# A change to a kernel

A Trainium2 kernel in raw Bass. Each change is traced through the code before it is run; then its result is given, and at the end why.

## The inputs

From the reference program:

~~~python
D_MODEL = 1024
BATCH = 1
SEQ = 512
DEPTH = 1
HG_HEADS = 4
HG_KDIM = 128
HG_VDIM = 128
HG_KWIDTH = HG_HEADS * HG_KDIM
HG_WIDTH = HG_HEADS * HG_VDIM
DA_HEADS = 4
DA_HEAD_DIM = 64
DA_WIDTH = DA_HEADS * 2 * DA_HEAD_DIM
MIX_WIDTH = HG_WIDTH + DA_WIDTH
IN_SIZES = (HG_KWIDTH, HG_KWIDTH, HG_WIDTH, HG_WIDTH, DA_WIDTH, DA_WIDTH, DA_WIDTH)
IN_WIDTH = sum(IN_SIZES)
D_FF = -(-8 * D_MODEL // (3 * 256)) * 256
CHUNK = 64
Q_BLOCK = 128
EPS = 1e-6
N_MOD = 6
HEAD_DIM = 64
NSA_HEADS = 8
NSA_KV_GROUPS = 2
NSA_REP = NSA_HEADS // NSA_KV_GROUPS
SB_HEADS = 8
CMP_BLOCK = 32
CMP_STRIDE = 16
CMP_HIDDEN = 2 * HEAD_DIM
SEL_BLOCK = 64
SEL_TOPK = 8
WINDOW = 512
SEL_Q_CHUNK = 64
D_FF_2 = -(-8 * D_MODEL // (3 * 256)) * 256
RMS_EPS = 1e-6
NEG_INF = -1e30
FORCE_PRIORITY = 1e4
ATTN_SCALE = 1.0 / math.sqrt(HEAD_DIM)
NSA_Q_DIM = NSA_HEADS * HEAD_DIM
NSA_KV_DIM = 6 * NSA_KV_GROUPS * HEAD_DIM
NSA_GATE_DIM = 3 * NSA_HEADS
SB_QKV_DIM = 3 * SB_HEADS * HEAD_DIM
def setup_inputs(seed=0):
    out = dict(first_inputs(seed))
    for name, value in second_inputs(seed + 1).items():
        if name != "x":
            out[name + "_2"] = value
    return out
def setup_inputs(seed=0):
    import zlib
    import numpy as np
    out = dict(_drawn_inputs(seed))
    spreads = {}
    factors = {'b_ada': 4.121,
     'norm1_w': 7.383,
     'hgrn_gnorm_w': 8.0,
     'diff_lambda_q1': 4.001,
     'diff_lambda_k1': 64.0,
     'diff_lambda_q2': 64.0,
     'diff_subln_w': 64.0,
     'norm2_w': 8.0,
     'cmp_pos_k_2': 200.0,
     'cmp_pos_v_2': 23.843,
     'diff_lambda_k2': 8.0}
    for name, (base, spread) in spreads.items():
        noise = np.random.default_rng([zlib.crc32(name.encode()), seed]).standard_normal(out[name].shape)
        drawn = base * np.exp(spread * noise) if base else spread * noise
        out[name] = __import__('jax').numpy.asarray(drawn.astype(out[name].dtype))
    for name, factor in factors.items():
        out[name] = (out[name] * factor).astype(out[name].dtype)
    return out
~~~

## The kernel

This version passes the check below. Parts that the changes do not touch are left out, as marked.

~~~python
from contextlib import ExitStack
import concourse.bass as bass
from concourse import mybir
F32 = mybir.dt.float32
F32R = mybir.dt.float32r
I32 = mybir.dt.int32
ALU = mybir.AluOpType
ACT = mybir.ActivationFunctionType
AX_X = mybir.AxisListType.X
ds = bass.ds
P = 128
T = 512
# ... lines 13 to 34 left out
U1, H1, Y1 = 1, 1, 1
# ... lines 36 to 38 left out
def plan():
    order = [
        Phase("in1", 4, 2, 2, 0), Phase("a1", 7, 2, 2, 0), Phase("da1", 1, 6, 6, 0),
# ... lines 42 to 48 left out
        ph.u0, ph.a0, ph.d0 = u, a, d
        u, a, d = u + ph.iters * ph.units, a + ph.iters * ph.act, d + ph.iters * ph.dve
    return {ph.name: ph for ph in order}, u
def build(nc, t_in, out):
    PH, UNITS = plan()
    ctx = ExitStack()
    with ctx:
# ... lines 56 to 69 left out
        wraw = at("wraw", [P, 2, KT * P])
        wh = at("wh", [P, 2, KT * P], F32R)
        wl = at("wl", [P, 2, KT * P], F32R)
# ... lines 73 to 201 left out
        w_in = [sem("w_in0"), sem("w_in1")]
        w_hi, w_split = sem("w_hi"), sem("w_split")
        unit_done = sem("unit_done")
# ... lines 205 to 242 left out
        W = {n: wview(n) for n in ("w_in", "w_out", "w_ffn_gate", "w_ffn_up", "w_ffn_down", "w_in_2",
# ... lines 244 to 247 left out
        def unit_source(name, i, c, snap):
            def ds(first, n):
                return bass.ds(first if isinstance(first, int) else snap(first), n)
            if name in TILES:
                tile = TILES[name][i * PH[name].units + c]
                return W["w_in"][:, :, tile * P:(tile + 1) * P], KT, P
# ... lines 254 to 294 left out
        RIDE = {"in1": [(i, i + 1, 0, 8) for i in range(4)],
                "a1": [(i, i + 1, 0, 12) for i in range(6)] + [(6, 7, None, 0)],
                "ff1": [(0, 2, 0, 22), (2, 22, 1, -2)], "down1": [(0, 4, 1, 20)]}
        MOD0 = {"in1": 8, "a1": 12, "ff1": 22, "down1": 44}
        TILES = {"in1": [4, 0, 5, 6, 7, 8, 1, 9], "a1": [2, 10, 3, 11, 16, 20, 12, 13, 14, 15, 24, 17, 21, 25],
# ... lines 300 to 304 left out
        A1_UNITS, SLOTS = len(TILES["a1"]), 8 * HEADS1
# ... lines 306 to 309 left out
        SPLIT_AT = {slot_of(KT * n - 1) + 1 if n else 0: n for n in range(A1_UNITS)}
# ... lines 311 to 341 left out
        def _(sp):
            def load_unit(ph, i, c):
# ... lines 344 to 346 left out
                dst = wraw[:, slot, 0:nk * P].rearrange("p (k f) -> p k f", k=nk)[:, :, 0:n]
                if not (isinstance(u, int) and u < 2):
                    sp.wait_ge(w_split, u - 1)
                sp.dma_start(dst, src).then_inc(w_in[slot], 16)
# ... lines 351 to 403 left out
            gemm("a1")
# ... lines 405 to 548 left out
        def _(pe):
            def passes(bank, slot, nk, rh, rl, k0, first, last, tiles=None):
                for k in range(nk):
                    if tiles is not None:
                        pe.wait_ge(tiles[0], tiles[1] + k + 1)
                    a = wh[:, slot, k * P:(k + 1) * P]
                    b = wl[:, slot, k * P:(k + 1) * P]
# ... lines 556 to 558 left out
                mm.then_inc(unit_done, 1)
            def passes_both(banks, slots, rh, rl, n_before, before_tile=None):
                for k in range(KT):
# ... lines 562 to 564 left out
                    for bank, slot in zip(banks, slots):
                        a = wh[:, slot, k * P:(k + 1) * P]
                        b = wl[:, slot, k * P:(k + 1) * P]
# ... lines 568 to 570 left out
                        if k == KT - 1:
                            mm.then_inc(unit_done, 1)
            def take(ph, i, c):
                pe.wait_ge(w_split, i * ph.units + (ph.u0 + c + 1))
# ... lines 575 to 693 left out
            nc.tensor.transpose(B[6][:, 0:P], v1[:], ident[:]).then_inc(unit_done, U1)
# ... lines 695 to 711 left out
            def a1_slot(p):
                ph = PH["a1"]
                for n, k in (divmod(x, KT) for x in range(SLOT_END[p - 1] if p else 0, SLOT_END[p])):
# ... lines 715 to 718 left out
                    a = wh[:, slot, k * P:(k + 1) * P]
                    nc.tensor.matmul(bank[:], a, uh[:, k, :], start=(k == 0), stop=False)
                    nc.tensor.matmul(bank[:], a, ul[:, k, :], start=False, stop=False)
                    mm = nc.tensor.matmul(bank[:], wl[:, slot, k * P:(k + 1) * P], uh[:, k, :], start=False,
                                          stop=(k == KT - 1))
                    if k == KT - 1:
                        mm.then_inc(unit_done, 1)
# ... lines 726 to 832 left out
            def fill1(m, second):
# ... lines 834 to 846 left out
                for k, p in (divmod(x, 3) for x in (range(cut, m1) if second else range(m0, cut))):
                    mm = nc.tensor.matmul(B[1][:], (wl if p == 2 else wh)[:, slot, k * P:(k + 1) * P],
                                          (rl if p == 1 else rh)[:, k, :], start=(k == 0 and p == 0),
                                          stop=(3 * k + p == end - 1))
                if second and m1 == end:
                    mm.then_inc(unit_done, 1)
# ... lines 853 to 961 left out
            def fill(m, second):
# ... lines 963 to 971 left out
                for k, p in (divmod(x, 3) for x in (range(cut, m1) if second else range(m0, cut))):
                    mm = nc.tensor.matmul(B[1][:], (wl if p == 2 else wh)[:, slot, k * P:(k + 1) * P],
                                          (ul if p == 1 else uh)[:, k, :], start=(k == 0 and p == 0),
                                          stop=(k == KT - 1 and p == 2))
                if second and m1 == 3 * KT:
                    mm.then_inc(unit_done, 1)
# ... lines 978 to 1089 left out
        def _(act):
# ... lines 1091 to 1115 left out
            def drain(name, dst, col0, func, part=None):
                ph = PH[name]
                def body(i, m, chunk):
                    for c in range(2):
                        act.wait_ge(unit_done, i * 2 + (ph.u0 + c + 1) + U1)
                        A(dst[:, ds(i * 2 + (col0 + c), 1), :].rearrange("p a t -> p (a t)"),
                          B[(ph.u0 + c) % 2][:], func).then_inc(drain_a, 1)
                    if m is not None:
                        mod_drain(m, chunk, i + MOD0[name])
                over(act, name, body, part=part)
            def residual_squares(name, k, scale=None):
                ph = PH[name]
                for t in range(KT):
                    act.wait_ge(drain_v, ph.d0 + t + 1)
                    square(k, t, SQ_ROOT if scale is None else scale[:, t:t + 1])
                    if scale is not None:
                        raw_square(t)
                    if name in RIDE and t % 2:
                        mod_drain(1, RIDE[name][0][3] + t // 2, t // 2 + MOD0[name])
            def final_squares(k):
                ph = PH["down2"]
                for t in range(KT):
                    act.wait_ge(drain_v, ph.d0 + t + 1)
                    square(k, t)
                    if t < KT - 1:
                        if t >= 2:
                            act.wait_ge(o_t, t - 1)
                        A(resw[:, t % 2], res[:, t, :], ACT.Copy, scale=vt2[:, NORM_F + t:NORM_F + t + 1]).then_inc(o_n, 1)
                    if t:
                        act.wait_ge(o_t, t)
                        A(outb[:, :, (t - 1) * P:t * P], B[2 + (t - 1) % 2][:].rearrange("p (j f) -> p j f", j=NT),
                          ACT.Copy).then_inc(o_c, 1)
            def ffn(name, base):
                ph = PH[name]
                def body(i, m, chunk):
                    act.wait_ge(unit_done, i * 2 + (ph.u0 + 1) + U1)
                    A(sg[:, 0], B[0][:], ACT.Silu).then_inc(drain_a, 1)
                    act.wait_ge(h_ok, i + (base + H1 + 1))
                    A(hh[:, ds(i, 1), :].rearrange("p a t -> p (a t)"), hf[:, 0], ACT.Copy).then_inc(hh_ok, 1)
                    if m is not None:
                        mod_drain(m, chunk, i + MOD0[name])
                over(act, name, body)
            act.wait_ge(ct_in, 32)
            A(sc_c[:], ct[:], ACT.Silu).then_inc(setup_a, 1)
            nc.scalar.preload_act_table(ACT.Sqrt)
            act.wait_ge(const_ok, 5)
            for j in range(NT):
                act.wait_ge(x_in[j], 16)
                if j:
                    act.wait_ge(x_ms, j)
                A(tn[:, 0:2], xin[:, j, :].rearrange("p (a f) -> p a f", a=2), ACT.Square, scale=SQ_ROOT,
                  accum_out=xms[:, j:j + 1]).then_inc(x_ms, 1)
            act.wait_ge(x_ms, NT)
            A(std, xms, ACT.Sqrt, bias=epst).then_inc(x_std, 1)
            act.wait_ge(n_col, 1)
            for j in range(NT):
                A(xn[:, j, :], xin[:, j, :], ACT.Copy, scale=rcol[:, j:j + 1]).then_inc(x_norm, 1)
            for k in range(KT):
                act.wait_ge(y_turned, k + 1)
                A(yt[:, k, :], B[k % 4][:], ACT.Copy).then_inc(y_kept, 1)
            act.wait_ge(vecT, 1)
            A(vt1[:], B[6][:, 0:P], ACT.Copy)
            A(vt2[:], B[6][:, P:2 * P], ACT.Copy).then_inc(vecT_out, 1)
            act.wait_ge(y_kept, KT)
            for g_, (a, b) in enumerate(PAIRS):
                act.wait_ge(gain0_ok, g_ + 1)
                for t in range(a, b):
                    if t >= 4:
                        act.wait_ge(n_ul, t - 3)
                    A(tn[:, t % 4], yt[:, t, :], ACT.Identity, bias=mod1[:, t:t + 1], scale=gain[:, 0, t:t + 1])
                    A(uh[:, t, :], yt[:, t, :], ACT.Identity, bias=mod1[:, t:t + 1],
                      scale=gain[:, 0, t:t + 1]).then_inc(n_uh, 1)
            def a1_drain(n):
                ph = PH["a1"]
                act.wait_ge(unit_done, ph.u0 + n + 1 + U1)
                A(p1[:, TILES["a1"][n], :], B[(ph.u0 + n) % 2][:], ACT.Copy).then_inc(drain_a, 1)
            def log_decay(h):
                act.wait_ge(g_k, h + 1)
                A(ff[:], ff[:], ACT.Ln).then_inc(g_ln, 1)
            def exp_level(h, lv):
                act.wait_ge(g_x, 9 * h + lv + 1)
                if lv < 7:
                    m = LEVELS[lv]
                    xv = xx[:, lv % 2].rearrange("p (n c) -> p n c", c=2 * m)
                    A(xv[:, :, m:2 * m], xv[:, :, m:2 * m], ACT.Exp)
                    A(xv[:, :, 0:m], xv[:, :, 0:m], ACT.Exp, scale=-1.0).then_inc(g_e, 1)
# ... lines 1202 to 1208 stand in the diff
                    mod_drain(0, MOD_AT[p], MOD_AT[p], B[3])
            for n, tile in enumerate(TILES["in1"]):
                act.wait_ge(unit_done, PH["in1"].u0 + n + 1 + U1)
                A(p1[:, tile, :], B[(PH["in1"].u0 + n) % 2][:],
                  ACT.Sigmoid if 4 <= tile < 8 else ACT.Copy).then_inc(drain_a, 1)
                if n % 2 and n < 8:
                    mod_drain(0, 8 + n // 2, 8 + n // 2)
                if n == 1:
                    act.wait_ge(setup_v, 5)
                    A(lsc[:, 4:12], lsc[:, 4:12], ACT.Exp)
                    A(lsc[:, 20:22], lsc[:, 20:22], ACT.Exp).then_inc(setup_a, 1)
                if n == 5:
                    log_decay(0)
                if n == 6:
                    exp_level(0, 0)
            for h in range(HEADS1):
# ... lines 1225 to 1230 stand in the diff
                exp_level(h, 8)
                if h + 1 < HEADS1:
                    log_decay(h + 1)
                act.wait_ge(g_turn, 2 * h + 2)
                A(kht[:], B[3][:], ACT.Copy).then_inc(g_turned, 1)
                if h + 1 < HEADS1:
                    exp_level(h + 1, 0)
                else:
                    a1_drain(A1_UNITS - 1)
                    for n in range(HEADS1):
                        A(p1[:, 12 + n, :], p1[:, 12 + n, :], ACT.Silu).then_inc(silu_ok, 1)
                act.wait_ge(g_o, h + 1)
                A(p1[:, 8 + h, :], B[2][:], ACT.Copy)
                for c in range(NT):
                    if h or c:
                        act.wait_ge(ss_ok, 4 * h + c)
                    mm = A(junk[:, 0:P], B[2][:, c * P:(c + 1) * P], ACT.Square,
                           scale=SQ_SCALE, accum_out=ssh[:, 4 * h + c:4 * h + c + 1])
                    mm.then_inc(ss_ok, 1)
            nc.scalar.preload_act_table(ACT.Sqrt)
            act.wait_ge(rs_ok, 2)
            A(rsh[:, 0:16], ssh[:, 0:16], ACT.Sqrt, bias=epst, scale=SQ_BACK / P).then_inc(rs_ok, 1)
            def da_exps(m):
                i = m % NT
                act.wait_ge(m_ok, m + 1)
                for ab in range(2):
                    c = 2 * i + ab
                    z = z1[2 * (m % 3) + ab][:, 0:ZLEN[i]]
                    A(z, z, ACT.Exp, bias=nmx[:, c:c + 1], scale=SCALE,
                      accum_out=sums[:, c:c + 1]).then_inc(e_ok, 1)
            def da_taken(m):
                i = m % NT
                act.wait_ge(t_ok, m + 1)
                if m >= 2:
                    act.wait_ge(pv_ok, m - 1)
                A(wt1[m % 2][:, 0:ZLEN[i]], B[2 + m % 2][:, 0:ZLEN[i]], ACT.Copy).then_inc(wt_ok, 1)
            def output_squares(h):
                act.wait_ge(o_clamped, h + 1)
                for c in range(NT):
                    act.wait_ge(ss_ok, 16 + 4 * h + c)
                    A(junk1[:, 0:P], clamped[:, c * P:(c + 1) * P], ACT.Square, scale=SQ_SCALE,
                      accum_out=ssh[:, 16 + 4 * h + c:17 + 4 * h + c]).then_inc(ss_ok, 1)
            for m in range(DA_TILES_N + 3):
                if m - 1 in HG_AT:
                    h = HG_AT[m - 1]
                    act.wait_ge(mx_f, h + 1)
                    A(mixh[:, h, :], p1[:, 12 + h, :], ACT.Copy).then_inc(mx_h, 1)
                if m >= 6 and m % NT == 2:
                    h = m // NT - 1
                    act.wait_ge(pv_ok, 4 * h + 4)
                    A(p1[:, 24 + h, :], B[0][:], ACT.Copy).then_inc(o_kept, 1)
                if m in V_AT:
                    h = V_AT[m]
                    act.wait_ge(v_turn, h + 1)
                    A(vd1[:, h % 2], spare(m)[:], ACT.Copy).then_inc(v_turned, 1)
                if m in SUM_AT:
                    mod_drain(0, SUM_AT[m], SUM_AT[m], spare(m))
                if m < DA_TILES_N:
                    da_exps(m)
                if 2 <= m < DA_TILES_N + 2:
                    da_taken(m - 2)
                if m >= 7 and m % NT == 3:
                    output_squares(m // NT - 1)
                if m < 12 and m % 2:
                    n = m // 2
                    act.wait_ge(unit_done, PH["da1"].u0 + n + 1 + U1)
                    A(p1[:, TILES["da1"][n], :], B[1][:], ACT.Copy).then_inc(drain_a, 1)
            nc.scalar.preload_act_table(ACT.Sqrt)
            output_squares(HEADS1 - 1)
            act.wait_ge(rs_ok, 5)
            A(rsh[:, 16:32], ssh[:, 16:32], ACT.Sqrt, bias=epst, scale=SQ_BACK / P).then_inc(rs_ok, 1)
            for h in range(HEADS1):
                act.wait_ge(mx_f, HEADS1 + h + 1)
                A(mixh[:, HEADS1 + h, :], p1[:, 16 + h, :], ACT.Copy).then_inc(mx_h, 1)
            nc.scalar.preload_act_table(ACT.Sqrt)
            residual_squares("out1", 1)
            norm_std(1)
            act.wait_ge(wf_ok, 2)
            A(wfs[:], wfs[:], ACT.Sqrt).then_inc(wf_ok, 1)
            norm_u(1, mod1[:, 24:32])
# ... lines 1311 to 1317 left out
            for c in range(2):
                bank = B[(ph.u0 + c) % 2]
                act.wait_ge(unit_done, ph.u0 + c + 1 + U1)
                for g_ in range(GROUPS):
                    A(kds[0:64, c, g_, :], bank[64 * g_:64 * g_ + 64, :], ACT.Copy)
                    mm = A(kds[64:128, c, g_, 0:T - 1], bank[64 * g_:64 * g_ + 64, 1:T], ACT.Copy)
# ... lines 1324 to 1326 left out
            drain("qa2", qa, 0, ACT.Copy, part=(0, 1))
# ... lines 1328 to 1332 left out
            for r in range(REP):
                mm = A(hcr[:, :, r, :], hc[:, 1], ACT.Copy)
            mm.then_inc(c_hg, 1)
            drain("qa2", qa, 0, ACT.Copy, part=(1, 2))
            act.wait_ge(c_kv, 1)
            A(kc[:], B[2][:, 0:GROUPS * CPAD].rearrange("p (g n) -> p g n", g=GROUPS), ACT.Copy).then_inc(c_kvc, 1)
            A(vc[:], B[3][:, 0:P].rearrange("p (g d) -> p g d", g=GROUPS), ACT.Copy).then_inc(c_kvc, 1)
            def kv_drain(c):
                ph = PH["kv2"]
                bank, part = B[(ph.u0 + c) % 2], KV_PARTS[c]
                act.wait_ge(unit_done, ph.u0 + c + 1 + U1)
                if part in (2, 4):
                    for g_ in range(GROUPS):
                        for half in range(2):
                            mm = A(kdup[64 * half:64 * half + 64, part // 2 - 1, g_, :],
                                   bank[64 * g_:64 * g_ + 64, :], ACT.Copy)
                elif part in (3, 5):
                    mm = A(vswT[:, part // 2 - 1, :], bank[:], ACT.Copy)
# ... lines 1351 to 1353 left out
            def take_tile(n):
                act.wait_ge(v2_turn, n + 1)
                bank = B[2 + n % 2]
                if n == 0:
                    mm = A(gt[:], bank[:].rearrange("p (i c) -> p i c", i=NT)[:, :, 0:24], ACT.Copy)
                else:
                    mm = A(vsw[:, n - 1] if n < 3 else vbt[:, n - 3], bank[:], ACT.Copy)
# ... lines 1361 to 1372 left out
            def fill_drain(m):
# ... lines 1374 to 1377 left out
                act.wait_ge(unit_done, ph.u0 + n + 1 + U1)
                if ph.name == "b2":
                    A(qkvb[:, n, :], B[1][:], ACT.Copy).then_inc(drain_a, 1)
                else:
                    A(gs[:, n // 2 + 4 * (n % 2), :], B[1][:], ACT.Sigmoid).then_inc(drain_a, 1)
            def take_pair(m):
                act.wait_ge(a_pv, m + 1)
                A(mih[:, closes(m), :], B[0][:], ACT.Copy).then_inc(mh_ok, 1)
            def pair_taken(m):
# ... lines 1387 to 1389 left out
                for ab in range(2):
                    act.wait_ge(a_t, 2 * m + ab + 1)
                    A(wt2[2 * (m % 2) + ab][:, 0:ZLEN[i]], B[2 + ab][:, 0:ZLEN[i]], ACT.Copy).then_inc(a_wt, 1)
# ... lines 1393 to 1410 left out
            for m in range(ATT_TILES + 3):
# ... lines 1412 to 1422 left out
                if m == 0:
                    act.wait_ge(c_t, 1)
                    A(wct[:, 0], B[2][:], ACT.Copy)
                    A(wct[:, 1], B[3][:], ACT.Copy).then_inc(c_wt, 1)
                fill_drain(m)
            act.wait_ge(ml_ok, 8)
            for i in range(KT):
                if i >= 4:
                    ph = PH["mergeB"]
                    for c in range(2):
                        act.wait_ge(unit_done, ph.u0 + 4 * (i - 4) + c + 1 + U1)
# ... lines 1434 to 1436 left out
                A(yh[:, i, :], yf[:, 0], ACT.Copy).then_inc(y_h, 1)
# ... lines 1438 to 1448 left out
            for j in (1, 3):
                A(outb[:, j, 0:D - P], outb[:, j, 0:D - P], ACT.Copy, scale=rcol[:, j:j + 1]).then_inc(o_row[j], 1)
                A(outb[:, j, D - P:D], B[5 + j % 2][:, j * P:(j + 1) * P], ACT.Copy, scale=rcol[:, j:j + 1]).then_inc(o_row[j], 1)
        @block.vector
        def _(v):
            V = nc.vector
            seq = [0]
            def split(u, slot, landed=None, nk=KT):
                first = isinstance(u, int) and u < 2
                v.wait_ge(w_in[slot], 16 * (u // 2 + 1) if landed is None else landed)
                if not first:
                    v.wait_ge(unit_done, u - 1 + U1)
                n = nk * P
                V.tensor_copy(wh[:, slot, 0:n], wraw[:, slot, 0:n]).then_inc(w_hi, 1)
                v.wait_ge(w_hi, u + 1)
                V.tensor_tensor(wl[:, slot, 0:n], wraw[:, slot, 0:n], wh[:, slot, 0:n].bitcast(F32),
                                ALU.subtract).then_inc(w_split, 1)
            def ahead(ph, i, c, nk=KT):
                uc = ph.u0 + c + 1
                landed = None if isinstance(i, int) else i * (8 * ph.units) + 16 * (uc // 2 + 1)
                split(i * ph.units + uc, uc % 2, landed, nk)
# ... lines 1470 to 1496 left out
            def first_lo(t):
                v.wait_ge(n_uh, t + 1)
                V.tensor_tensor(ul[:, t, :], tn[:, t % 4], uh[:, t, :].bitcast(F32), ALU.subtract).then_inc(n_ul, 1)
# ... lines 1500 to 1513 left out
            def add_residual(name, gates, skip_last=False):
                ph = PH[name]
                per = ph.units // 2
                def body(i, last=False):
                    for t in range(2):
# ... lines 1519 to 1521 left out
                        v.wait_ge(unit_done, i * ph.units + (ph.u0 + (t + 1) * per) + U1)
# ... lines 1523 to 1537 left out
            def norm_u(nu, shift):
                v.wait_ge(gain_ok, nu)
                v.wait_ge(n_rstd, nu)
                for t in range(KT + 1):
# ... lines 1542 to 1544 left out
                        V.scalar_tensor_tensor(tn[:, t % 4], res[:, t, :], gain[:, nu, t:t + 1], B[7][:],
                                               op0=ALU.mult, op1=ALU.mult).then_inc(n_t, 1)
                    if t:
                        s = t - 1
                        v.wait_ge(n_uh, KT * nu + s + 1)
                        V.scalar_tensor_tensor(ul[:, s, :], tn[:, s % 4], shift[:, s:s + 1],
                                               uh[:, s, :].bitcast(F32), op0=ALU.add,
                                               op1=ALU.subtract).then_inc(n_ul, 1)
            def gains(nu, modt, vt, norm_row, sc_col):
                V.scalar_tensor_tensor(gain[:, nu, :], modt[:, sc_col:sc_col + 8], 1.0,
                                       vt[:, norm_row:norm_row + 8], op0=ALU.add, op1=ALU.mult).then_inc(gain_ok, 1)
            def ffn(name, base):
                ph = PH[name]
                def body(i, begun=False):
                    if not begun:
                        ahead(ph, i, 0)
                    ahead(ph, i, 1)
                    v.wait_ge(unit_done, i * 2 + (ph.u0 + 2) + U1)
                    v.wait_ge(drain_a, i + (ph.a0 + 1))
                    V.tensor_tensor(hf[:, 0], sg[:, 0], B[1][:], ALU.mult).then_inc(h_ok, 1)
                    v.wait_ge(hh_ok, i + (base + 1))
                    V.tensor_tensor(hl[:, ds(i, 1), :].rearrange("p a t -> p (a t)"), hf[:, 0],
                                    hh[:, ds(i, 1), :].rearrange("p a t -> p (a t)").bitcast(F32),
                                    ALU.subtract).then_inc(hl_ok, 1)
                body(0, begun=True)
                loop(ph, body, (1, ph.iters))
            sv = [0]
            def link(ins):
                ins.then_inc(setup_v, 1)
                sv[0] += 1
                v.wait_ge(setup_v, sv[0])
            V.memset(tiny[:, 45:46], 0.0).then_inc(drain_v, 2)
            V.memset(tiny[:, 46:47], 0.0).then_inc(h_ok, H1)
            V.memset(tiny[:, 47:48], 0.0).then_inc(y_f, Y1)
            v.wait_ge(g_iota, 2)
            mk = [0]
            def mlink(ins):
                ins.then_inc(g_zero, 1)
                mk[0] += 1
                v.wait_ge(g_zero, mk[0])
            S_, T_ = lmask[:, 6, :], lmask[:, 7, :]
            gtm, xor, ge, lt = (scrap[:, n, :] for n in range(4))
            mlink(V.tensor_tensor(gtm, T_, S_, ALU.is_gt))
            mlink(V.tensor_tensor(xor, T_, S_, ALU.bitwise_xor))
            mlink(V.tensor_scalar(lmask[:, 7, :], xor, 0.0, None, ALU.is_equal))
            def level_masks(levels):
                for lv in levels:
                    m = LEVELS[lv]
                    mlink(V.tensor_scalar(ge, xor, float(m), None, ALU.is_ge))
                    mlink(V.tensor_scalar(lt, xor, float(2 * m), None, ALU.is_lt))
                    mlink(V.tensor_tensor(ge, ge, lt, ALU.mult))
                    mlink(V.tensor_tensor(lmask[:, lv, :], ge, gtm, ALU.mult))
            level_masks(range(7))
            v.wait_ge(x_std, 1)
            V.reciprocal(rcol, std).then_inc(n_col, 1)
            for k in range(KT):
                v.wait_ge(x_turned, k + 1)
                V.tensor_copy(res[:, k, :], B[k % 4][:]).then_inc(x_kept, 1)
            v.wait_ge(setup_a, 1)
            mod_products(0, 0, KT)
            split(0, 0)
            split(1, 1)
            v.wait_ge(vecT_out, 1)
            first_mods(0)
            first_mods(1)
            mod_products(1, 0, 4)
            first_lo(0)
            mod_products(1, 4, 6)
            first_lo(1)
            mod_products(1, 6, KT)
            first_lo(2)
            first_lo(3)
            mod_products(2, 0, 2)
            first_mods(2)
            mod_products(2, 2, 6)
            first_lo(4)
            mod_products(2, 6, KT)
            first_lo(5)
            first_mods(3)
            first_lo(6)
# ... lines 1625 to 1631 stand in the diff
                V.tensor_scalar(ff[:], fk, oml[:, h:h + 1], lbs[:, h:h + 1], ALU.mult, ALU.add).then_inc(g_f, 1)
                v.wait_ge(g_f, h + 1)
                V.tensor_scalar(fk, ff[:], -1.0, 1.0, ALU.mult, ALU.add).then_inc(g_k, 1)
            def decay_sums(h):
                v.wait_ge(g_ln, h + 1)
                V.tensor_tensor_scan(bb[:], rmask[:], ff[:], 0.0, ALU.mult, ALU.add).then_inc(g_bb, 1)
                v.wait_ge(g_bb, h + 1)
            def exponents(lv):
                m = LEVELS[lv]
                bv = bb[:].rearrange("p (n c) -> p n c", c=2 * m)
                xv = xx[:, lv % 2].rearrange("p (n c) -> p n c", c=2 * m)
                ref = bv[:, :, m - 1:m].broadcast_to([P, T // (2 * m), 2 * m])
                V.tensor_tensor(xv, bv, ref, ALU.subtract).then_inc(g_x, 1)
            split(2, 0)
            split(3, 1)
            l0, l1 = vt1[:, LB:LB + 4], vt1[:, LB + 4:LB + 8]
            link(V.tensor_tensor(lsc[:, 0:4], l0, l1, ALU.max))
            link(V.tensor_tensor(lsc[:, 4:8], l0, lsc[:, 0:4], ALU.subtract))
            link(V.tensor_tensor(lsc[:, 8:12], l1, lsc[:, 0:4], ALU.subtract))
            v.wait_ge(lam_in, 16 * 4)
            for m in range(2):
                link(V.tensor_tensor_reduce(lamv[:, 2 * m, :], lamv[:, 2 * m, :], lamv[:, 2 * m + 1, :], 1.0, 0.0,
                                            ALU.mult, ALU.add, lsc[:, 20 + m:21 + m]))
            split(4, 0)
            v.wait_ge(setup_a, 2)
            link(V.tensor_tensor(lsc[:, 12:16], lsc[:, 4:8], lsc[:, 8:12], ALU.add))
            link(V.reciprocal(lsc[:, 16:20], lsc[:, 12:16]))
            link(V.tensor_tensor(lbs, lsc[:, 4:8], lsc[:, 16:20], ALU.mult))
            link(V.tensor_scalar(oml, lbs, -1.0, 1.0, ALU.mult, ALU.add))
            link(V.tensor_tensor(lsc[:, 22:23], lsc[:, 20:21], lsc[:, 21:22], ALU.subtract))
            link(V.tensor_scalar(nlam, lsc[:, 22:23], LAMBDA_INIT, -1.0, ALU.add, ALU.mult))
            split(5, 1)
            split(6, 0)
            forget(0)
            split(7, 1)
            v.wait_ge(const_ok, 5 + 2)
            decay_sums(0)
            exponents(0)
            split(8, 0)
            for h in range(HEADS1):
                q, fk = p1[:, h, :], p1[:, 4 + h, :]
                def products(lv):
                    m = LEVELS[lv]
                    n = 7 * h + lv
                    if lv == 0:
                        v.wait_ge(drain_a, DRAINED[h])
                    v.wait_ge(g_e, 9 * h + lv + 1)
                    if n >= 2:
                        v.wait_ge(g_p, 8 * h + lv - 1 if lv >= 2 else 8 * (h - 1) + 8)
                    if h and lv < 2:
                        v.wait_ge(g_turn, 2 * h)
                    ev = xx[:, lv % 2].rearrange("p (n c) -> p n c", c=2 * m)
                    for dst, src, a in ((ql, q, m), (kl, fk, 0)):
                        dv = dst[:, lv % 2].rearrange("p (n c) -> p n c", c=2 * m)
                        sv_ = src.rearrange("p (n c) -> p n c", c=2 * m)
                        V.tensor_tensor(dv[:, :, a:a + m], sv_[:, :, a:a + m], ev[:, :, a:a + m],
                                        ALU.mult).then_inc(g_qk, 1)
                def merge(lv):
                    n = 8 * h + lv
                    v.wait_ge(g_p, n + 1)
                    if n:
                        v.wait_ge(g_a, n)
                    if h and lv == 0:
                        v.wait_ge(g_o, h)
                    V.copy_predicated(am[:].rearrange("p (c t) -> p c t", c=NT),
                                      lmask[:, lv, :].unsqueeze(1).broadcast_to([P, NT, P]),
                                      B[4 + n % 4][:].rearrange("p (c t) -> p c t", c=NT)).then_inc(g_a, 1)
                if h == 0:
                    v.wait_ge(g_cleared, 3)
                for lv in range(7):
                    if lv + 1 < 7:
                        if lv:
                            v.wait_ge(g_qk, 2 * (7 * h + lv))
                        elif h:
                            v.wait_ge(g_s, 3 * h)
                        exponents(lv + 1)
                    products(lv)
                    if lv:
                        merge(lv - 1)
                    if 8 * h + lv in SPLIT_AT:
                        split_next(SPLIT_AT[8 * h + lv])
# ... lines 1713 to 1715 left out
                V.tensor_tensor(xx[:, 0].rearrange("p (c t) -> p c t", c=NT),
                                bb[:].rearrange("p (c t) -> p c t", c=NT)[:, :, P - 1:P].broadcast_to([P, NT, P]),
                                bb[:].rearrange("p (c t) -> p c t", c=NT), ALU.subtract).then_inc(g_x, 2)
# ... lines 1719 to 1727 left out
                if 8 * h + 7 in SPLIT_AT:
                    split_next(SPLIT_AT[8 * h + 7])
# ... lines 1730 to 1801 left out
            def mix_rest(h):
                v.wait_ge(mx_h, h + 1)
                V.tensor_tensor(mixl[:, h, :], p1[:, 12 + h, :], mixh[:, h, :].bitcast(F32),
                                ALU.subtract).then_inc(mx_l, 1)
            def add_out1(ph, t, bank):
                v.wait_ge(unit_done, ph.u0 + t + 1 + U1)
                V.scalar_tensor_tensor(res[:, t, :], bank[:], mod1[:, 16 + t:17 + t], res[:, t, :],
                                       op0=ALU.mult, op1=ALU.add).then_inc(drain_v, 1)
            def split_out1(name, t):
                u = PH[name].u0 + t
                split(u, u % 2, None, NT)
# ... lines 1813 to 1815 left out
            for m in range(DA_TILES_N + 3):
# ... lines 1817 to 1840 left out
                if m < DA_TILES_N + 2 and m % 2 == 0:
                    if m < 10:
                        u = PH["da1"].u0 + m // 2 + 1
                        split(u, u % 2)
# ... lines 1845 to 1869 left out
            for t in range(KT):
                if t + 1 < KT:
                    split_out1("out1", t + 1)
                else:
                    split(PH["ff1"].u0, PH["ff1"].u0 % 2)
                add_out1(PH["out1"], t, OUT1_BANKS[t])
            split(PH["ff1"].u0 + 1, (PH["ff1"].u0 + 1) % 2)
# ... lines 1877 to 1880 left out
            split(PH["kc2"].u0 + 1, (PH["kc2"].u0 + 1) % 2)
# ... lines 1882 to 1926 left out
            V.tensor_tensor(z3, z3, cmx.unsqueeze(2).broadcast_to([P, 32, CPAD]), ALU.subtract).then_inc(c_v, 1)
# ... lines 1928 to 1944 left out
            def rest_of_pair(pair):
                v.wait_ge(mh_ok, pair + 1)
                V.tensor_tensor(mil[:, pair, :], B[0][:], mih[:, pair, :].bitcast(F32),
                                ALU.subtract).then_inc(ml_ok, 1)
            def fill_split(m):
# ... lines 1950 to 1952 left out
                split(u, u % 2, None, 4 if u >= PH["mergeA"].u0 else KT)
# ... lines 1954 to 2020 left out
            def unit_after(ph, i, c):
# ... lines 2022 to 2024 left out
                split(u, u % 2, None, 4 if short else KT)
            def y_rest(i):
                v.wait_ge(y_h, i + 1)
                V.tensor_tensor(yl[:, i, :], yf[:, 0], yh[:, i, :].bitcast(F32), ALU.subtract).then_inc(y_l, 1)
            unit_after(PH["mergeA"], 0, 0)
            rest_of_pair(7)
            for i in range(KT):
# ... lines 2032 to 2037 left out
                for b in range(2):
                    if ph.name == "mergeB":
                        v.wait_ge(drain_a, ph.a0 + 2 * j + b + 1)
                    v.wait_ge(unit_done, ph.u0 + ph.units * j + ph.units - 2 + b + 1 + U1)
# ... lines 2042 to 2050 left out
            split(PH["ff2"].u0 + 1, (PH["ff2"].u0 + 1) % 2)
# ... lines 2052 to 2069 left out
_INS = [
    "x", "c", "w_ada", "b_ada", "norm1_w", "w_in", "hgrn_lb_logits", "hgrn_gnorm_w", "diff_lambda_q1",
# ... lines 2072 to 2091 left out
~~~

## The check

Each version is built for the chip and then run in the instruction-level simulator with its race detector on. The run must end, and the outputs must be finite and agree with the reference within bounds. A version can fail by a data race, a semaphore race, a deadlock, NaN or inf, wrong values, a read of memory that it has not written, or a refusal by the build. The simulator fills memory that was never written with NaN and refuses most reads of bytes that still belong to an earlier tile.

## Change 1, to the kernel above

~~~diff
--- before.py
+++ after.py
@@ -1202,7 +1202,16 @@
                 else:
                     src, dst = (bb[:], xx[:, 1]) if lv == 7 else (xx[:, 0], xx[:, 0])
                     A(dst, src, ACT.Exp).then_inc(g_e, 1)
+            def cast_next(n):
+                u = PH["a1"].u0 + n + 1
+                slot = u % 2
+                act.wait_ge(w_hi, u)
+                act.wait_ge(w_in[slot], 16 * (u // 2 + 1))
+                act.wait_ge(unit_done, u - 1 + U1)
+                A(wh[:, slot, :], wraw[:, slot, :], ACT.Copy).then_inc(w_hi, 1)
             def drains_of_slot(p):
+                if p in SPLIT_AT and p % 8 != 6:
+                    cast_next(SPLIT_AT[p])
                 if p in DRAIN_AT:
                     a1_drain(DRAIN_AT[p])
                 if p in MOD_AT:
@@ -1225,6 +1234,8 @@
                 act.wait_ge(g_turn, 2 * h + 1)
                 A(vtm[:], B[3][:], ACT.Copy).then_inc(g_turned, 1)
                 for lv in range(1, 8):
+                    if lv == 7 and 8 * h + 6 in SPLIT_AT:
+                        cast_next(SPLIT_AT[8 * h + 6])
                     exp_level(h, lv)
                     drains_of_slot(8 * h + lv - 1)
                 drains_of_slot(8 * h + 7)
@@ -1625,7 +1636,10 @@
             first_lo(7)
             def split_next(n):
                 u = PH["a1"].u0 + n + 1
-                split(u, u % 2)
+                slot = u % 2
+                v.wait_ge(w_hi, u + 1)
+                V.tensor_tensor(wl[:, slot, :], wraw[:, slot, :], wh[:, slot, :].bitcast(F32),
+                                ALU.subtract).then_inc(w_split, 1)
             def forget(h):
                 fk = p1[:, 4 + h, :]
                 v.wait_ge(drain_a, DRAINED[4 + h])
~~~

### Trace

1. Hunks in order.
   - ACT gains `cast_next(n)`: `u = PH["a1"].u0 + n + 1`, `slot = u % 2`. It waits on `w_hi`, `w_in[slot]` and `unit_done`, copies `wraw[:, slot, :]` to `wh[:, slot, :]`, and increments `w_hi`.
   - `drains_of_slot(p)` calls it first when `p in SPLIT_AT and p % 8 != 6`.
   - The ACT level loop calls it before `exp_level(h, 7)` when `8 * h + 6 in SPLIT_AT`.
   - Vector `split_next(n)` no longer calls `split`. It waits `w_hi >= u + 1`, then writes `wl` and increments `w_split`.

2. Numbers. `in1` has 4 × 2 = 8 units and `u0` = 0. `a1` has 7 × 2 = 14 units and `u0` = 8. So `cast_next(n)` handles u = 9 + n: 9 in slot 1, 10 in slot 0, up to n = 13, u = 22 (slot 0), which is the first unit of `da1`. Vector splits u = 0 to 8 itself, the last being `split(8, 0)`, which leaves `w_hi` at 9.

3. First trip, n = 0, key 0. ACT waits `w_hi >= 9`, given by `split(8, 0)`. It waits `w_in[1] >= 16 * 5 = 80`: slot 1 has loads 1, 3, 5, 7, 9, five loads of 16. It waits `unit_done >= 8 + U1 = 9`, meaning units 0 to 7 are complete; unit 7 is the previous user of slot 1. The copy makes `w_hi` 10, exactly what Vector's `u + 1` asks. Middle, n = 6, u = 15: `w_hi >= 15`, `w_in[1] >= 128` (eight loads), `unit_done >= 15`, so units through 13 are done. Last, n = 13, u = 22: `w_hi >= 22`, `w_in[0] >= 192` (loads 0, 2, ..., 22 are twelve), `unit_done >= 22`, so units through 20. All counts agree with the removed `split`.

4. Removed waits on Vector: `w_in[slot]` and `unit_done >= u - 1 + U1`. Does the write of `wl` still follow PE's reads of unit u - 2? ACT waits that same `unit_done` before the copy, the increment rides on the copy, and Vector waits for it. PE to ACT to Vector is a chain of completions. The DMA's bytes in `wraw` reach Vector's read by the same chain.

5. Can the next load overwrite `wraw` under a reader? Load u + 2 waits `w_split >= u + 1`. That increment is on Vector's subtract of unit u, itself behind ACT's copy. Both readers have finished by then.

6. Can ACT overwrite `wh[slot]` while Vector subtracts unit u - 2? PE's unit u - 2 needed its split first, by the lines of `take`; the waits in `a1_slot` itself (715 to 718) are left out. With the unit complete, as `unit_done` shows, the old `wh` has been consumed. ACT may get one unit ahead of Vector, but in the other slot.

7. Two engines now increment `w_hi`. Can a wait be met by the wrong increment? The tenth comes from ACT only after it saw 9, and each later copy waits for its predecessor's value. Vector's next own increment is `split(23, 1)` at `m == 0` of the `da1` loop. Before it, `split_next(13)` waits `w_hi >= 23`. `split(8, 0)` waiting for 9 may see 10, but 10 implies 9. Increment n therefore always belongs to unit n - 1.

8. Deadlock, ordinary levels. At p = 8h + lv, lv up to 5, Vector issues `exponents(lv + 1)`, then `products(lv)`, `merge(lv - 1)`, then `split_next`. ACT reaches the cast after `exp_level(h, lv + 1)`, which needs `g_x >= 9h + lv + 2`. That increment comes from `exponents(lv + 1)`, already ahead of the split. `products(lv)` needs `g_e` of level lv, which ACT gave earlier. No cycle there.

9. Level 6. Vector does `split_next` at 8h + 6, and the increment of `g_x` by 2 for levels 7 and 8 is printed after the loop. With the cast inside `drains_of_slot(8h + 6)`, ACT would sit in `exp_level(h, 7)` waiting for Vector, and Vector would wait for the cast. The third hunk puts the cast before `exp_level(h, 7)`, and `p % 8 != 6` prevents a second cast. Each key gets exactly one.

10. Key 8h + 7. ACT calls `drains_of_slot(8h + 7)` after `exp_level(h, 7)` and before `exp_level(h, 8)`. Might Vector's omitted lines 1719 to 1727 wait for level 8's exponent before its split? Even so, ACT's cast waits on nothing from that split: its load waits for `w_split >= u - 1`, and `w_hi >= u` is its own earlier copy. ACT then passes on to level 8, whose `g_x` came with the increment of 2.

11. Does PE reach `unit_done` without the pending split? The key is `slot_of(KT * n - 1) + 1`, so a1 unit n - 1 (global u - 2) ends one slot before p. Its weights come from `split_next(n - 2)` and the following unit's from `split_next(n - 1)`, both at earlier keys. `a1_drain(n - 1)` waits `8 + n + U1`, the same value as the cast. Unit n - 1 shares a bank with unit n - 3, whose drain belongs to an earlier slot if `DRAIN_AT` follows unit ends; that table is left out. With 112 k-tiles over 32 slots, units end more than two slots apart.

12. Key at a head's start, p = 8h. Vector now depends on ACT passing `g_turn >= 2h + 1` and `g_o >= h`. Of Vector's work, `g_o` needs only the preceding head's. The PE lines for `g_turn` are left out; the new head's turn of v has no printed need for the split at that slot.

13. `mod_drain` in slot p - 1 also now stands before Vector's split at p. Its producers are in unprinted lines, so only the placement is visible: it belongs to the preceding slot.

14. Legality and values. ACT reads and writes SBUF, 1024 elements, under the width limit of 64K that the Trainium skill page "ScalarE: Activation LUTs" gives. It already writes `F32R` targets such as `mixh` with copies. That page says copy is present in every table set, so no table is lost. Whatever rounding the high part takes, `wl = wraw - wh` is computed from the stored value, and the product uses both.

15. Same-engine neighbours. The cast is followed by `exp_level` or `mod_drain`, on other buffers (`xx`, `mod1`). Vector's read of `wh` waits on a completion increment. The riskiest new access is the `wl` write without its own `unit_done` wait, and ACT's `act.wait_ge(unit_done, u - 1 + U1)` closes it through `w_hi`. The riskiest order is level 6, closed by the early cast. What remains is unseen PE and mod ordering at the slots. The forecast is a pass.

Verdict before the run: it passes the check (chance of passing: 84 in 100).

### Result

The version passed the check. It also gave the right result on a Trainium2 chip.

## Why change 1 passed

A near version deadlocked:

~~~text
DeadlockException: Deadlock detected!
simulate(): machine quiescent with 12 timeline(s) still parked — deadlock:
  Core 0: ACT waits for DVE, DVE waits for ACT.
  The program has branches, so an instruction said to be still to come may never run.
  Core 0: ACT is stuck at I-6938 (Activation, kernel.py:1204): g_x (Sem171) is 16 and must be >= 17. DVE I-8700 (TensorTensor, kernel.py:1728) would add 2, but comes 4 instructions after I-8694, where DVE is stuck; 16 more instructions would add to it.
[cut]
~~~

From that version to this one:

~~~diff
--- before.py
+++ after.py
@@ -1211,5 +1211,5 @@
                 A(wh[:, slot, :], wraw[:, slot, :], ACT.Copy).then_inc(w_hi, 1)
             def drains_of_slot(p):
-                if p in SPLIT_AT:
+                if p in SPLIT_AT and p % 8 != 6:
                     cast_next(SPLIT_AT[p])
                 if p in DRAIN_AT:
@@ -1235,4 +1235,6 @@
                 A(vtm[:], B[3][:], ACT.Copy).then_inc(g_turned, 1)
                 for lv in range(1, 8):
+                    if lv == 7 and 8 * h + 6 in SPLIT_AT:
+                        cast_next(SPLIT_AT[8 * h + 6])
                     exp_level(h, lv)
                     drains_of_slot(8 * h + lv - 1)
~~~

The easiest place to break was level 6. Vector runs `split_next(SPLIT_AT[8 * h + lv])` at level 6 before the subtraction that ends `.then_inc(g_x, 2)`. That split now begins with `v.wait_ge(w_hi, u + 1)`, which only ACT's cast can meet. ACT's `drains_of_slot(8 * h + lv - 1)` for that slot follows `exp_level(h, 7)`, which waits `g_x >= 9h + 8`.

The near version cast there. Its message has ACT needing `g_x` 17, which is h = 1, level 7, while `g_x` is 16: nine from head 0 and seven from head 1. DVE is stuck at I-8694, and I-8700, which would add 2, comes later. The message does not name DVE's semaphore; it is likely `w_hi` at slot 14.

The passing version casts under `if lv == 7 and 8 * h + 6 in SPLIT_AT:` before `exp_level(h, lv)`, and `p % 8 != 6` stops a second cast. At levels 0 to 5 the next `exponents(lv + 1)` already precedes the split.

Data order holds because ACT waits for the load, for unit u - 2 and for the previous `w_hi`, and Vector waits for ACT's completion increment. These rules come from the code; the cycle comes from the message.

The trace in hindsight. Step 9 decided it: it traced exactly the cycle in the near version's message. At least two statements are false. Step 9: "The third hunk puts the cast before `exp_level(h, 7)`"; it is the second hunk of the change, the third being Vector's `split_next`. Step 11: "units end more than two slots apart"; 14 units end within 32 slots, so the 13 gaps sum to at most 31 and cannot all be three or more. The average is about 2.3. The semaphore counts for units 9, 15 and 22 recount correctly.

Steps 10 to 13 rested partly on left-out Vector, PE, mod and `DRAIN_AT` lines. The simulator pass settles that those orders neither deadlock nor race there, and the chip run separately gave the right result.

To carry over. When half of a step moves to another engine, check at each call place that the helper issues its half before it waits for anything the original engine issues only after its own half.
